# A change to a kernel

A Trainium2 kernel in raw Bass. Each change is traced through the code before it is run; then its result is given, and at the end why.

## The inputs

From the reference program:

~~~python
D_MODEL = 1024
BATCH = 1
SEQ = 1024
DEPTH = 2
DEC_BATCH = 1
DEC_SEQ = 32
PAST_LEN = 256
CHUNK = 64
Q_BLOCK = 128
N_A = (DEPTH + 1) // 2
N_B = DEPTH - N_A
PLE_DIM = 256
EPS = 1e-6
NEG = -1e30
H_A = 16
Q_RANK = 512
KV_RANK = 256
QK_NOPE = 64
QK_ROPE = 32
V_DIM = 64
ROPE_THETA = 10000.0
MLA_SCALE = (QK_NOPE + QK_ROPE) ** -0.5
H_B = 16
KV_H_B = 4
HD_B = 64
G_B = H_B // KV_H_B
FOX_SCALE = HD_B ** -0.5
FORGET_BIAS = 3.0
D_FF = ((8 * D_MODEL + 3 * 256 - 1) // (3 * 256)) * 256
kernel_name = "yoco_mla_fox_streaming_step"
_drawn_inputs = setup_inputs
def setup_inputs(seed: int = 0) -> dict:
    key = jax.random.key(seed)
    ks = iter(jax.random.split(key, 48))
    def nrm(shape, scale=1.0):
        return scale * jax.random.normal(next(ks), shape, jnp.float32)
    def gain(shape):
        return 1.0 + 0.05 * nrm(shape)
    d = D_MODEL
    return {
        "x_prompt": nrm((BATCH, SEQ, d)),
        "x_sample": nrm((DEC_BATCH, DEC_SEQ, d)),
        "p_prompt": nrm((DEPTH, BATCH, SEQ, PLE_DIM)),
        "p_sample": nrm((DEPTH, DEC_BATCH, DEC_SEQ, PLE_DIM)),
        "cache_ckv": nrm((N_A, DEC_BATCH, PAST_LEN, KV_RANK)),
        "cache_kr": nrm((N_A, DEC_BATCH, PAST_LEN, QK_ROPE)),
        "cache_k": nrm((DEC_BATCH, PAST_LEN, KV_H_B, HD_B)),
        "cache_v": nrm((DEC_BATCH, PAST_LEN, KV_H_B, HD_B)),
        "cache_logf": jax.nn.log_sigmoid(FORGET_BIAS + nrm((DEC_BATCH, PAST_LEN, H_B))),
        "w_dq": nrm((N_A, d, Q_RANK), d ** -0.5),
        "g_q": gain((N_A, Q_RANK)),
        "w_uq": nrm((N_A, Q_RANK, H_A * (QK_NOPE + QK_ROPE)), Q_RANK ** -0.5),
        "w_dkv": nrm((N_A, d, KV_RANK + QK_ROPE), d ** -0.5),
        "g_kv": gain((N_A, KV_RANK)),
        "w_uk": nrm((N_A, KV_RANK, H_A, QK_NOPE), KV_RANK ** -0.5),
        "w_uv": nrm((N_A, KV_RANK, H_A, V_DIM), KV_RANK ** -0.5),
        "w_oa": nrm((N_A, H_A * V_DIM, d), (H_A * V_DIM) ** -0.5),
        "g_shared": gain((d,)),
        "w_kb": nrm((d, KV_H_B * HD_B), d ** -0.5),
        "w_vb": nrm((d, KV_H_B * HD_B), d ** -0.5),
        "w_f": nrm((d, H_B), d ** -0.5),
        "b_f": FORGET_BIAS + 0.5 * nrm((H_B,)),
        "w_qb": nrm((N_B, d, H_B * HD_B), d ** -0.5),
        "w_ob": nrm((N_B, H_B * HD_B, d), (H_B * HD_B) ** -0.5),
        "g_mix_pre": gain((DEPTH, d)),
        "g_mix_post": gain((DEPTH, d)),
        "g_ffn_pre": gain((DEPTH, d)),
        "g_ffn_post": gain((DEPTH, d)),
        "w_gate": nrm((DEPTH, d, D_FF), d ** -0.5),
        "w_up": nrm((DEPTH, d, D_FF), d ** -0.5),
        "w_down": nrm((DEPTH, D_FF, d), D_FF ** -0.5),
        "w_ple": nrm((DEPTH, PLE_DIM, d), PLE_DIM ** -0.5),
        "g_ple_gate": gain((DEPTH, d)),
        "w_ple_gate": nrm((DEPTH, d, d), d ** -0.5),
        "g_ple_post": gain((DEPTH, d)),
    }
def setup_inputs(seed=0):
    import zlib
    import numpy as np
    out = dict(_drawn_inputs(seed))
    spreads = {}
    factors = {'g_ple_gate': 4.271}
    for name, (base, spread) in spreads.items():
        noise = np.random.default_rng([zlib.crc32(name.encode()), seed]).standard_normal(out[name].shape)
        drawn = base * np.exp(spread * noise) if base else spread * noise
        out[name] = __import__('jax').numpy.asarray(drawn.astype(out[name].dtype))
    for name, factor in factors.items():
        out[name] = (out[name] * factor).astype(out[name].dtype)
    return out
~~~

## The kernel

This version passes the check below. Parts that the changes do not touch are left out, as marked.

~~~python
from contextlib import ExitStack
import concourse.bass as bass
from concourse import mybir
F32 = mybir.dt.float32
F32R = mybir.dt.float32r
ACT = mybir.ActivationFunctionType
ALU = mybir.AluOpType
AX = mybir.AxisListType
P = 128
D = 1024
KD = D // P
SEQ, DEC, PAST = 1024, 32, 256
T = SEQ + DEC
TK = T + PAST
NB = 3
TB = T // NB
# ... lines 17 to 20 left out
Q_RANK, KV_RANK, NOPE, ROPE, VD = 512, 256, 64, 32, 64
KVH, HD = 4, 64
PLE = 256
F = 2816
NF = F // P
# ... lines 26 to 29 left out
LIN = [("dq", 4, "mix_pre0"), ("dkv", 2, "mix_pre0"), ("kr", 1, "mix_pre0"), ("uk", 2, None),
       ("uv", 2, None), ("uq", 8, "q"), ("oa", 8, None), ("ffn0", 3 * NF, "ffn_pre0"),
       ("pe0", 2, None), ("pg0", 8, "ple_gate0"),
       ("kb", 2, "shared"), ("wf", 1, "shared"), ("vb", 2, "shared_v"), ("qb", 8, "mix_pre1"),
       ("ob", 8, None), ("ffn1", 3 * NF, "ffn_pre1"), ("pe1", 2, None), ("pg1", 8, "ple_gate1")]
GAINS = ["mix_pre0", "q", "mix_post0", "ffn_pre0", "ffn_post0", "ple_gate0", "ple_post0", "shared",
# ... lines 36 to 54 stand in the diff
GROUP0 = {}
_at = 0
for _n, _c in GROUPS:
    GROUP0[_n] = _at
    _at += _c
LBANKS = 6
CHAIN = [("post", 0), ("post", 1), ("pre", 0), ("post", 2), ("pre", 1), ("pre", 2)]
NORMS = ([("s0", "pre", b) for b in range(NB)] + [("s1", "q", b) for b in range(NB)]
# ... lines 63 to 65 left out
NORM_AT = {n: i for i, n in enumerate(NORMS)}
# ... lines 67 to 95 left out
def chunk(c):
    s, i, k0, n = CHUNKS[c % (2 * HC)]
    last = k0 + n == (3 if i == 8 else i + 1)
    return s + c // (2 * HC) * PAIR, i, k0, n, last
def chunks_of(s):
    at = s // PAIR * 2 * HC
    return [at + c for c, x in enumerate(CHUNKS) if x[0] == s % PAIR]
# ... lines 103 to 108 stand in the diff
    return j * (2 * PER_UNIT[name]) + (GROUP0[name] + PER_UNIT[name] * (slot + 1))
HI_COUNT = [sum(n[1] != "post" for n in NORMS[:k + 1]) for k in range(len(NORMS))]
def build_program(nc, io):
    with ExitStack() as ctx:
        base = (nc.sbuf_base + 31) // 32 * 32
        end = nc.sbuf_usable_end
        def at(name, shape, dt, offset):
            n = 4
            for x in shape[1:]:
                n *= x
            n = (n + 31) // 32 * 32
            assert base + offset + n <= end, (name, base + offset + n - end)
            return nc.alloc_sbuf_tensor_at(name, shape, dt, offset=base + offset), offset + n
        res, o = at("residual", [P, KD, T], F32, 0)
        n_off = o
        nh, o = at("act_hi", [P, KD, T], F32R, o)
        nl, o = at("act_lo", [P, KD, T], F32R, o)
        cvh, _ = at("latent_hi", [P, 2, TK], F32R, n_off + 4 * T * 4)
        cvl, _ = at("latent_lo", [P, 2, TK], F32R, n_off + KD * T * 4 + 4 * T * 4)
# ... lines 128 to 132 left out
        scr = o
# ... lines 134 to 136 left out
        top = o
# ... lines 138 to 140 left out
        ident_r, o = at("ident_r", [P, P], F32R, o)
        mask_r, o = at("mask_r", [P, 2, P], F32R, o)
        epsc, o = at("eps_col", [P, 8], F32, o)
# ... lines 144 to 149 stand in the diff
        cc, o = at("cached_latent", [P, 2, PAST], F32, scr + 4 * (2 * KD * TB + 4 * TB))
        krf, o = at("rope_key", [ROPE, T], F32, o)
        assert o <= top
        krt, _ = at("rope_table_k", [2 * ROPE, T], F32, scr - 4 * T)
# ... lines 154 to 163 stand in the diff
        fe, o = at("forget_e", [H, T], F32, o)
        fu, o = at("forget_u", [H, T], F32, o)
        fl, o = at("forget_l", [H, T], F32, o)
# ... lines 167 to 186 left out
        ps = ctx.enter_context(nc.psum_tensor("ps", [P, 8, 512], F32))
        def sem(name):
            return ctx.enter_context(nc.semaphore(name))
        const_in = sem("const_in")
        ones_set = sem("ones_set")
# ... lines 192 to 198 stand in the diff
        lin_ev = sem("lin_ev")
        n_sq, n_mm, n_rt = sem("norm_squares"), sem("norm_sum"), sem("norm_root")
        n_rs, n_ap, n_hi, n_done = sem("norm_rstd"), sem("norm_applied"), sem("norm_hi"), sem("norm_done")
        kv_raw = sem("kv_raw")
        tab_in, cache_in, p_in = sem("tab_in"), sem("cache_in"), sem("p_in")
        cc_hi, cc_lo = sem("cc_hi"), sem("cc_lo")
        q_raw = sem("q_raw")
        kr_a, kr_done = sem("kr_products"), sem("kr_done")
        q_done = sem("q_done")
        st_out = [sem("st_out0"), sem("st_out1")]
        ckv_out, kr_out, lf_out, nck_out, y_out = (sem("ckv_out"), sem("kr_out"), sem("lf_out"),
                                                   sem("nck_out"), sem("y_out"))
        fg_rd, fu_rd, fd_rd = sem("ffn_gate_rd"), sem("ffn_up_rd"), sem("ffn_down_rd")
        f_sg, f_u, f_hi, f_lo, f_acc = (sem("ffn_silu"), sem("ffn_mul"), sem("ffn_hi_done"),
                                        sem("ffn_lo_done"), sem("ffn_acc"))
        p_hi, p_lo, g_mul = sem("ple_hi_done"), sem("ple_lo_done"), sem("gate_mul")
        fx_a, fx_v = sem("forget_act"), sem("forget_dve")
        at_raw, at_khi, at_split = sem("at_raw"), sem("at_split_hi"), sem("at_split")
# ... lines 217 to 227 left out
        def bank(g):
            return g % LBANKS
        kA, vA, qA, qB, nck = io["kA"], io["vA"], io["qA"], io["qB"], io["nck"]
        def turned(c, buf):
            _, i, _, n, _ = chunk(c)
# ... lines 233 to 236 left out
        def out_part(c, i, buf):
            _, tile, _, _, last = chunk(c)
# ... lines 239 to 245 left out
        def score_tile(tile):
            M = P if tile < 8 else DEC
# ... lines 248 to 252 left out
        def _(sp):
            def load_unit(name, slot, use, unit):
                if not (isinstance(use, int) and use == 0):
# ... lines 256 to 262 stand in the diff
            sp.dma_start(gains[:], io["gains"]).then_inc(const_in, 16)
            sp.dma_start(ident[:], io["ident"]).then_inc(const_in, 16)
            for b in range(NB):
                sp.dma_start(res[:, :, b * TB:(b + 1) * TB], io["xT"][:, :, b * TB:(b + 1) * TB]).then_inc(x_in[b], 16)
# ... lines 267 to 334 left out
            for r in range(2):
                rows = slice(NOPE + r * ROPE, NOPE + (r + 1) * ROPE)
                sp.dma_start(kraw[rows, 0:T], io["kr_out"]).then_inc(at_kr, 16)
                sp.dma_start(kraw[rows, T:TK], io["ckrT"]).then_inc(at_kr, 16)
            attn_loads(0, 0, True)
# ... lines 340 to 349 stand in the diff
                    load_unit(name, s, USED[name][s], u0 + s)
                with sp.Fori(0, NF - 1) as f:
                    for k, (s, df) in enumerate(((0, 1), (2, 0), (1, 1))):
                        load_unit(name, s, f + (USED[name][s] + df), f * 3 + (u0 + 2 + k))
# ... lines 354 to 363 stand in the diff
            fence(sp, "sp", 4)
            for name, j in (("wf", 0), ("vb", 0), ("vb", 1)):
                lin_load(name, j)
# ... lines 367 to 377 left out
            with sp.Fori(0, 4) as i:
                lin_load_pair("qb", i)
                for m in range(2):
                    sp.wait_ge(lin_ev, i * 6 + (GROUP0["qb"] + NB * (m + 1)))
# ... lines 382 to 404 left out
        def _(pool):
            LAST = {}
            def split(slot, use, gain, gained=None, free=None):
                raw = wraw[:, slot, :]
                pool.wait_ge(w_raw[slot], use * 16 + 16)
                if gain is not None:
                    g = gains[:, GAIN_AT[gain]:GAIN_AT[gain] + 8].unsqueeze(2).to_broadcast((P, 8, P))
                    raw8 = raw.rearrange("p (k m) -> p k m", k=8)
                    pool.tensor_tensor(raw8, raw8, g, ALU.mult).then_inc(w_gain[slot], 1)
                    pool.wait_ge(w_gain[slot], gained + 1)
                if free is not None:
                    pool.wait_ge(*free)
                pool.tensor_tensor(wh[:, slot, :], raw, ones[:, 0:1].to_broadcast((P, UW)), ALU.mult).then_inc(w_hi[slot], 1)
                pool.wait_ge(w_hi[slot], use + 1)
                pool.tensor_tensor(wl[:, slot, :], raw, wh[:, slot, :].bitcast(F32), ALU.subtract).then_inc(w_rdy[slot], 1)
            def lin_split(name, j, gain):
# ... lines 421 to 426 stand in the diff
                with pool.Fori(1, n) as i:
                    for s in range(2):
                        split(s, i + USED[name][s], gain, i + GAINED[name][s],
                              (lin_rd, (i - 1) * (2 * PER_UNIT[name]) + group_after(name, s, 0)))
                for s in range(2):
                    LAST[s] = (lin_rd, group_after(name, s, n - 1))
            def attn_split(layer, parity, h, first):
# ... lines 434 to 443 left out
                for hi, lo, raw, rows, n in parts:
                    one = (ones[0:rows, 0:1].to_broadcast((rows, n)) if n else
                           ones[:, 0:1].unsqueeze(2).to_broadcast((P, KT - 1, VD)))
                    last = pool.tensor_tensor(hi, raw, one, ALU.mult)
                last.then_inc(at_khi, 1)
                pool.wait_ge(at_khi, h + 1)
                for hi, lo, raw, rows, n in parts:
                    last = pool.tensor_tensor(lo, raw, hi.bitcast(F32), ALU.subtract)
# ... lines 452 to 468 left out
            for r in (slice(64, 96), slice(96, 128)):
                for b in range(2):
                    last = pool.tensor_tensor(kh[r, b, :], kraw[r, :], ones[r, 0:1].to_broadcast((ROPE, TK)), ALU.mult)
            last.then_inc(at_fix, 1)
            pool.wait_ge(at_fix, 1)
            for r in (slice(64, 96), slice(96, 128)):
                for b in range(2):
                    last = pool.tensor_tensor(kl[r, b, :], kraw[r, :], kh[r, b, :].bitcast(F32), ALU.subtract)
            last.then_inc(at_fix, 1)
            pool.wait_ge(at_fix, 2)
            for b in range(2):
                attn_split(0, b, b, True)
            with pool.Fori(1, H // 2) as i:
                for b in range(2):
# ... lines 483 to 489 stand in the diff
                for s in range(2):
                    split(s, u[s], gain, g[s], LAST[s])
                def tile(f, down_free):
                    split(0, f + (u[0] + 1), gain, f + (g[0] + 1), (fg_rd, f * 3 + (3 * f0 + 3)))
                    split(2, f + u[2], None, None, down_free)
                    split(1, f + (u[1] + 1), gain, f + (g[1] + 1), (fu_rd, f * 3 + (3 * f0 + 3)))
                tile(0, LAST.get(2))
                with pool.Fori(1, NF - 1) as f:
                    tile(f, (fd_rd, f * 24 + 24 * f0))
                split(2, u[2] + NF - 1, None, None, (fd_rd, 24 * (f0 + NF - 1)))
                LAST[0], LAST[1] = (fg_rd, 3 * (f0 + NF)), (fu_rd, 3 * (f0 + NF))
# ... lines 501 to 507 stand in the diff
            fence(pool, "pool", 4)
            lin_split("wf", 0, "shared")
# ... lines 510 to 513 left out
            for b in range(2):
                pool.memset(qh[HD:HD + 1, b, :].bitcast(F32), 1.0)
                last = pool.memset(ql[HD:HD + 1, b, :].bitcast(F32), 0.0)
            last.then_inc(at_fix, 1)
# ... lines 518 to 526 left out
        def _(pe):
# ... lines 528 to 531 left out
            def wcols(slot, c0, n):
                return wh[:, slot, c0:c0 + n], wl[:, slot, c0:c0 + n]
# ... lines 534 to 536 left out
            def lin_unit(g0, b0, slot, use, xh, xl, K, heads, M, blocks, first_waits=()):
                pe.wait_ge(w_rdy[slot], use + 1)
                n = 0
                for m in range(heads):
                    for b, (c, w) in enumerate(blocks):
                        if m == 0 and first_waits:
                            for s, v in first_waits[b]:
                                pe.wait_ge(s, v)
                        bank_free(g0 + n)
                        out = ps[0:M, (b0 + n) % LBANKS, 0:w]
                        for k in range(K):
                            ah, al = wcols(slot, (m * K + k) * P, M)
                            mm = three(out, ah, al, xh[:, k, c:c + w], xl[:, k, c:c + w], k == 0, k == K - 1)
                        n += 1
                        mm.then_inc(lin_rd, 1)
            TBL = [(b * TB, TB) for b in range(NB)]
# ... lines 553 to 559 left out
            def lin_loop(name, xh, xl, K=8, heads=1, waits=()):
                per = heads * NB
                for b in waits:
                    for s, v in b:
                        pe.wait_ge(s, v)
                with pe.Fori(0, 4) as i:
                    for s in range(2):
                        g = GROUP0[name] + s * per
                        lin_unit(i * (2 * per) + g, g, s, i + USED[name][s], xh, xl, K, heads, P, TBL)
            def norm(key, K):
                k = NORM_AT[key]
                pe.wait_ge(n_sq, k + 1)
                if k:
                    pe.wait_ge(n_rt, k)
                for j in range(K):
                    mm = nc.tensor.matmul(ps[:, 7, 0:TB], ones[:], sq[:, k % 2, j, :], start=(j == 0), stop=(j == K - 1))
                mm.then_inc(n_mm, 1)
# ... lines 577 to 582 stand in the diff
            for b in range(NB):
                norm(("s0", "pre", b), KD)
            lin_static("dq", nh, nl, waits=n_ready("s0"))
# ... lines 586 to 593 left out
            for half in range(2):
                pe.wait_ge(w_rdy[half], USED["uv"][half] + 1)
                for kt in range(KT):
# ... lines 597 to 599 left out
                    for k in range(2):
                        c = slice(kt * P, kt * P + rows)
                        bh, bl = wcols(half, k * 512, 512)
                        mm = three(ps[0:rows, bank(g), :], cvh[:, k, c], cvl[:, k, c], bh, bl, k == 0, k == 1)
# ... lines 604 to 606 left out
            def attn_pe(layer):
                rows = P if layer == 0 else HD + 1
                base_n = layer * H * STEPS
                def scores(pair_no, s, first):
# ... lines 611 to 616 left out
                    M = P if i < 8 else DEC
# ... lines 618 to 642 left out
                def turn(i, c, first):
                    s, tile, k0, n, _ = chunk(c)
                    M = P if tile < 8 else DEC
# ... lines 646 to 654 left out
                def pv(i, c, first):
# ... lines 656 to 662 left out
                    M = P if tile < 8 else DEC
# ... lines 664 to 667 left out
                    for j in range(n):
# ... lines 669 to 671 left out
                        mm = three(out, vh[0:kr, hp % 2, vt, :], vl[0:kr, hp % 2, vt, :], pth[0:kr, c % 2, j, 0:M],
# ... lines 673 to 695 left out
            attn_pe(0)
            fence(pe, "pe", 3)
            def ffn_pe(layer):
# ... lines 699 to 706 stand in the diff
                    if not (isinstance(f, int) and f == 0 and layer == 0 and d < 2):
                        pe.wait_ge(f_acc, f * 24 + (24 * f0 + d - 1))
# ... lines 709 to 753 stand in the diff
            for j in range(2):
                pe.wait_ge(w_rdy[j], USED["vb"][j] + 1)
            for tt in range(9):
# ... lines 757 to 759 left out
                for k in range(KD):
                    bh, bl = wcols(k // 4, (k % 4) * KVH * HD, KVH * HD)
                    c = slice(tt * P, tt * P + rows)
                    mm = three(ps[0:rows, bank(g), 0:KVH * HD], nh[:, k, c], nl[:, k, c], bh, bl, k == 0, k == KD - 1)
                mm.then_inc(lin_rd, 1)
            lin_loop("qb", nh, nl)
            fence(pe, "pe", 5)
# ... lines 767 to 774 stand in the diff
                act.wait_ge(lin_rd, g + 1)
                nc.scalar.activation(out, ps[0:rows, b, 0:w], func, **kw).then_inc(lin_ev, 1)
            SRC = {"q": (0, 4), "kv": (4, 2)}
            def squares(key, waits):
                k = NORM_AT[key]
                s, kind, b = key
                for sm, v in waits:
                    act.wait_ge(sm, v)
                if k >= 2:
                    act.wait_ge(n_done, k - 1)
                c = slice(b * TB, (b + 1) * TB)
                if kind == "pre":
                    src, K = res[:, :, c], KD
                elif kind == "post":
                    src, K = y[:, :, c], KD
                else:
                    k0, K = SRC[kind]
                    src = y[:, k0:k0 + K, c]
                nc.scalar.activation(sq[:, k % 2, 0:K, :], src, ACT.Square).then_inc(n_sq, 1)
            def rest(key, hi_waits=()):
                k = NORM_AT[key]
                s, kind, b = key
                width = {"q": Q_RANK, "kv": KV_RANK}.get(kind, D)
                act.wait_ge(n_mm, k + 1)
                if k >= 2:
                    act.wait_ge(n_rs, k - 1)
                nc.scalar.activation(rt[:, k % 2, :], ps[:, 7, 0:TB], ACT.Sqrt, bias=epsc[:, 0:1],
                                     scale=1.0 / width).then_inc(n_rt, 1)
                if kind != "post":
                    for sm, v in hi_waits:
                        act.wait_ge(sm, v)
                    act.wait_ge(n_ap, k + 1)
                    c = slice(b * TB, (b + 1) * TB)
                    if kind == "kv":
                        out, K = cvh[:, :, c], 2
                    elif kind == "q":
                        out, K = nh[:, 0:4, c], 4
                    else:
                        out, K = nh[:, :, c], KD
                    src = y[:, 6:8, c] if kind == "kv" else sq[:, k % 2, 0:K, :]
                    nc.scalar.activation(out, src, ACT.Copy).then_inc(n_hi, 1)
            def norms(keys, waits, hi_waits=()):
                last = None
                for key in keys:
                    squares(key, waits(key))
                    if last:
# ... lines 821 to 826 stand in the diff
                    if kind == "post":
                        return ready[b]
                    return [(n_done, NORM_AT[s, "post", b] + 1)]
                return waits
# ... lines 831 to 862 left out
            def attn_act(layer):
                base_n, base_c = layer * H * STEPS, layer * H * HC
                def exps(i, s, first):
                    tile = ORDER[s % STEPS]
                    M = P if tile < 8 else DEC
# ... lines 868 to 904 left out
            def ffn_act(layer):
                f0 = layer * NF
                def tile(f, par, first):
                    for b in range(NB):
                        act.wait_ge(fg_rd, f * 3 + (3 * f0 + b + 1))
                        if not (first and layer == 0):
                            act.wait_ge(f_lo, f * 3 + (3 * f0 + b - 2))
                        nc.scalar.activation(sg[:, b, :], ps[:, b, 0:TB], ACT.Silu).then_inc(f_sg, 1)
                    for b in range(NB):
                        act.wait_ge(f_u, f * 3 + (3 * f0 + b + 1))
                        if not first:
                            if not (isinstance(f, int) and f + f0 < 2):
                                act.wait_ge(fd_rd, f * 24 + (24 * f0 - 24))
                        nc.scalar.activation(hh[:, par, b * TB:(b + 1) * TB], sg[:, b, :], ACT.Copy).then_inc(f_hi, 1)
                tile(0, 0, True)
                tile(1, 1, False)
                with act.Fori(1, NF // 2) as i:
                    for par in range(2):
                        tile(i * 2 + par, par, False)
# ... lines 924 to 960 stand in the diff
                act.wait_ge(st_out[m], 16 * (4 + KT + 8))
                for b in range(NB):
                    g = GROUP0["kb"] + m * NB + b
# ... lines 964 to 968 left out
            act.wait_ge(lin_ev, GROUP0["wf"] + NB)
# ... lines 970 to 990 left out
        def _(dve):
            V = nc.vector
            def norm(key):
# ... lines 994 to 997 left out
                K = {"q": 4, "kv": 2}.get(kind, KD)
# ... lines 999 to 1055 left out
            def attention(layer):
                base_n, base_c = layer * H * STEPS, layer * H * HC
                def neg_max(i, s):
                    k, tile = s % STEPS, ORDER[s % STEPS]
                    M = P if tile < 8 else DEC
                    dve.wait_ge(at_s, i * PAIR + (base_n + s + 1))
                    V.tensor_reduce(nmx[0:M, k:k + 1], score_tile(tile), AX.X, ALU.max, negate=True).then_inc(at_nm, 1)
                def normalise(i, s):
                    k, tile = s % STEPS, ORDER[s % STEPS]
                    M = P if tile < 8 else DEC
# ... lines 1066 to 1098 left out
                pair(H // 2, False, True)
            def ffn(layer):
                f0 = layer * NF
# ... lines 1102 to 1109 stand in the diff
                        V.tensor_copy(y[:, m, c], ps[:, 6 + d % 2, 0:TB]).then_inc(f_acc, 1)
                    else:
                        V.tensor_tensor(y[:, m, c], ps[:, 6 + d % 2, 0:TB], y[:, m, c], ALU.add).then_inc(f_acc, 1)
                def tile(f, par, first, second=False):
                    for _, what, x in events:
                        c = slice(x * TB, (x + 1) * TB)
                        if what == "down":
                            if not first:
                                down(f - 1, x, second)
                        elif what == "mul":
                            dve.wait_ge(f_sg, f * 3 + (3 * f0 + x + 1))
                            dve.wait_ge(fu_rd, f * 3 + (3 * f0 + x + 1))
                            V.tensor_tensor(sg[:, x, :], ps[:, 3 + x, 0:TB], sg[:, x, :], ALU.mult).then_inc(f_u, 1)
                        else:
                            dve.wait_ge(f_hi, f * 3 + (3 * f0 + x + 1))
                            V.tensor_tensor(hl[:, par, c], sg[:, x, :], hh[:, par, c].bitcast(F32),
                                            ALU.subtract).then_inc(f_lo, 1)
                tile(0, 0, True)
                tile(1, 1, False, True)
                with dve.Fori(1, NF // 2) as i:
# ... lines 1130 to 1136 stand in the diff
                    norm((f"s{s0}", k, b))
                ffn(layer)
                for k, b in CHAIN:
# ... lines 1140 to 1155 stand in the diff
            def chained(ins):
                link[0] += 1
                ins.then_inc(fx_v, 1)
# ... lines 1159 to 1174 left out
            scan(slice(SEQ, T), fcum[:, TK - 1:TK])
            chained(V.tensor_scalar(fcum[:], fcum[:], -1.0, None, ALU.mult))
            fence(dve, "dve", 5)
# ... lines 1178 to 1184 stand in the diff
        r, c = m.shape
        return m.reshape(r // P, P, c // width, width).transpose(2, 1, 0, 3).reshape(c // width, P, -1)
    def packed(tiles, n):
# ... lines 1188 to 1198 left out
    def ffn(i):
# ... lines 1200 to 1220 left out
    for name, n, _ in LIN:
# ... lines 1222 to 1281 left out
    io = {n: nc.dram_tensor(n, a.shape, F32, kind="ExternalInput").ap() for n, a in arrays.items()}
    def dram(name, shape, kind="Internal"):
        io[name] = nc.dram_tensor(name, shape, F32, kind=kind).ap()
# ... lines 1285 to 1321 left out
~~~

## The check

Each version is built for the chip and then run in the instruction-level simulator with its race detector on. The run must end, and the outputs must be finite and agree with the reference within bounds. A version can fail by a data race, a semaphore race, a deadlock, NaN or inf, wrong values, a read of memory that it has not written, or a refusal by the build. The simulator fills memory that was never written with NaN and refuses most reads of bytes that still belong to an earlier tile.

## Change 1, to the kernel above

~~~diff
--- before.py
+++ after.py
@@ -36,19 +36,25 @@
          "shared_v", "shared_v2", "mix_pre1", "mix_post1", "ffn_pre1", "ffn_post1", "ple_gate1",
          "ple_post1", "kv", "bf"]
 GAIN_AT = {name: 8 * i for i, name in enumerate(GAINS)}
+BLOCKWISE = ("oa", "pg0", "ob", "pg1")
+def slot_of(name, u):
+    if name.startswith("ffn"):
+        return u % 3
+    return (0, 1, 0, 1, 0, 1, 2, 0)[u] if name in BLOCKWISE else u % 2
 def unit_places():
-    first, used, gained = {}, {}, {}
+    first, used, gained, uses = {}, {}, {}, {}
     at, use, gain = 0, [0, 0, 0], [0, 0, 0]
     for name, n, g in LIN:
         first[name], used[name], gained[name] = at, list(use), list(gain)
         at += n
         for u in range(n):
-            s = u % 3 if name.startswith("ffn") else u % 2
+            s = slot_of(name, u)
+            uses[name, u] = s, use[s], gain[s]
             use[s] += 1
-            if g is not None and s < 2:
+            if g is not None and not (name.startswith("ffn") and s == 2):
                 gain[s] += 1
-    return first, used, gained, at
-UNIT0, USED, GAINED, UNITS = unit_places()
+    return first, used, gained, at, uses
+UNIT0, USED, GAINED, UNITS, USES = unit_places()
 GROUPS = [("dq", 12), ("dkv", 6), ("kr", 3), ("uk", 8 * KB), ("uv", 2 * KT), ("uq", 48), ("oa", 24),
           ("pe0", 24), ("pg0", 24), ("kb", 6), ("wf", 3), ("vb", 9), ("qb", 24), ("ob", 24),
           ("pe1", 24), ("pg1", 24)]
@@ -103,6 +109,8 @@
 D_AT = [16 + (9 * d) // 2 for d in range(24)]
 PER_UNIT = {"dq": 3, "dkv": 3, "kr": 3, "uk": 4 * KB, "uv": KT, "uq": 6, "oa": 3, "pe0": 12, "pg0": 3,
             "kb": 3, "wf": 3, "vb": 9, "qb": 3, "ob": 3, "pe1": 12, "pg1": 3}
+def group_place(n):
+    return (n // NB, n % NB) if n < 5 * NB else (5 + n % NB, n // NB - 5)
 def group_after(name, slot, j):
     if name == "vb":
         return GROUP0[name] + 9
@@ -144,6 +152,7 @@
         sq, o = at("squares", [P, 2, KD, TB], F32, scr)
         rt, o = at("root", [P, 2, TB], F32, o)
         rs, o = at("rstd", [P, 2, TB], F32, o)
+        norm_end = o
         stg, o = at("stage", [P, 2, TK], F32, scr)
         cs, o = at("rope_table", [P, T], F32, o)
         assert o <= top
@@ -154,10 +163,11 @@
         hh, o = at("ffn_hi", [P, 2, T], F32R, scr)
         hl, o = at("ffn_lo", [P, 2, T], F32R, o)
         sg, o = at("ffn_act", [P, NB, TB], F32, o)
-        praw, o = at("ple_raw", [P, 2, T], F32, scr)
-        ph, o = at("ple_hi", [P, 2, T], F32R, o)
-        pl, o = at("ple_lo", [P, 2, T], F32R, o)
+        pl, o = at("ple_lo", [P, 2, T], F32R, scr)
         gt, o = at("gate", [P, 2, TB], F32, o)
+        assert o <= scr + 4 * KD * TB and NORM_AT["s3", "pre", 2] % 2 == NORM_AT["s6", "pre", 2] % 2 == 0
+        ph, o = at("ple_hi", [P, 2, T], F32R, scr + 4 * KD * TB)
+        praw, o = at("ple_raw", [P, 2, T], F32, norm_end)
         assert o <= top
         yo = scr - 4 * KD * T
         fz, o = at("forget_z", [H, T], F32, yo)
@@ -192,7 +202,7 @@
         const_r = sem("const_r")
         x_in = [sem(f"x_in{b}") for b in range(NB)]
         w_raw = [sem(f"w_raw{s}") for s in range(3)]
-        w_gain = [sem(f"w_gain{s}") for s in range(2)]
+        w_gain = [sem(f"w_gain{s}") for s in range(3)]
         w_hi = [sem(f"w_hi{s}") for s in range(3)]
         w_rdy = [sem(f"w_rdy{s}") for s in range(3)]
         lin_rd = sem("lin_rd")
@@ -256,7 +266,8 @@
                     sp.wait_ge(w_rdy[slot], use)
                 sp.dma_start(wraw[:, slot, :], io["units"][unit]).then_inc(w_raw[slot], 16)
             def lin_load(name, j):
-                load_unit(name, j % 2, USED[name][j % 2] + j // 2, UNIT0[name] + j)
+                slot, use, _ = USES[name, j]
+                load_unit(name, slot, use, UNIT0[name] + j)
             def lin_load_pair(name, i):
                 for s in range(2):
                     load_unit(name, s, i + USED[name][s], i * 2 + (UNIT0[name] + s))
@@ -340,10 +351,14 @@
             with sp.Fori(1, H) as h:
                 attn_loads(0, h, False)
             fence(sp, "sp", 3)
+            def blockwise_loads(name):
+                with sp.Fori(0, 2) as i:
+                    lin_load_pair(name, i)
+                for j in range(4, 8):
+                    lin_load(name, j)
             def tail_loads(layer):
-                name = ("oa", "ob")[layer]
-                with sp.Fori(0, 4) as i:
-                    lin_load_pair(name, i)
+                sp.dma_start(praw[:], io["pT"][layer]).then_inc(p_in, 16)
+                blockwise_loads(("oa", "ob")[layer])
                 name = f"ffn{layer}"
                 u0 = UNIT0[name]
                 for s in range(2):
@@ -354,10 +369,7 @@
                 load_unit(name, 2, USED[name][2] + NF - 1, u0 + 3 * NF - 1)
                 for j in range(2):
                     lin_load(f"pe{layer}", j)
-                sp.wait_ge(n_done, NORM_AT[f"s{3 + 3 * layer}", "pre", 2] + 1)
-                sp.dma_start(praw[:], io["pT"][layer]).then_inc(p_in, 16)
-                with sp.Fori(0, 4) as i:
-                    lin_load_pair(f"pg{layer}", i)
+                blockwise_loads(f"pg{layer}")
             tail_loads(0)
             for j in range(2):
                 lin_load("kb", j)
@@ -421,6 +433,12 @@
                 s = j % 2
                 split(s, USED[name][s] + j // 2, gain, GAINED[name][s] + j // 2, LAST.get(s))
                 LAST[s] = (lin_rd, group_after(name, s, j // 2))
+            def blockwise_splits(name, gain):
+                for j in range(8):
+                    slot, use, gained = USES[name, j]
+                    split(slot, use, gain, gained, LAST.get(slot))
+                    done = NB * (j + 1) if j < 5 else 5 * NB + 2 * NB + (j - 5) + 1
+                    LAST[slot] = (lin_rd, GROUP0[name] + done)
             def lin_split_loop(name, gain, n=4):
                 for s in range(2):
                     split(s, USED[name][s], gain, GAINED[name][s], LAST.get(s))
@@ -483,7 +501,7 @@
                     attn_split(0, b, i * 2 + b, False)
             fence(pool, "pool", 3)
             def tail_splits(layer):
-                lin_split_loop(("oa", "ob")[layer], None)
+                blockwise_splits(("oa", "ob")[layer], None)
                 name, gain = f"ffn{layer}", f"ffn_pre{layer}"
                 u, g = USED[name], GAINED[name]
                 f0 = layer * NF
@@ -501,7 +519,7 @@
                 LAST[2] = (fd_rd, 24 * (f0 + NF))
                 for j in range(2):
                     lin_split(f"pe{layer}", j, None)
-                lin_split_loop(f"pg{layer}", f"ple_gate{layer}")
+                blockwise_splits(f"pg{layer}", f"ple_gate{layer}")
             tail_splits(0)
             for j in range(2):
                 lin_split("kb", j, "shared")
@@ -577,6 +595,24 @@
             def norm_chain(s):
                 for kind, b in CHAIN:
                     norm((s, kind, b), KD)
+            def blockwise(name, xh, xl, s, waits=()):
+                for b in waits:
+                    for sm, v in b:
+                        pe.wait_ge(sm, v)
+                with pe.Fori(0, 2) as i:
+                    for slot in range(2):
+                        g = GROUP0[name] + slot * NB
+                        lin_unit(i * (2 * NB) + g, g, slot, i + USED[name][slot], xh, xl, 8, 1, P, TBL)
+                g = GROUP0[name] + 4 * NB
+                slot, use, _ = USES[name, 4]
+                lin_unit(g, g, slot, use, xh, xl, 8, 1, P, TBL)
+                for b in range(NB):
+                    for u in range(5, 8):
+                        g = GROUP0[name] + 5 * NB + b * NB + (u - 5)
+                        slot, use, _ = USES[name, u]
+                        lin_unit(g, g, slot, use, xh, xl, 8, 1, P, TBL[b:b + 1])
+                        if b and u == 5:
+                            norm((s, "post", b - 1), KD)
             def n_ready(s, kind="pre"):
                 return [[(n_done, NORM_AT[s, kind, b] + 1)] for b in range(NB)]
             pe.wait_ge(ones_set, 1)
@@ -699,8 +735,8 @@
                 name = f"ffn{layer}"
                 u = USED[name]
                 f0 = layer * NF
-                def down(f, par, d):
-                    m, b = d // NB, d % NB
+                def down(f, par, d, blocks_first=False):
+                    m, b = (d % KD, d // KD) if blocks_first else (d // NB, d % NB)
                     if d == 0:
                         pe.wait_ge(w_rdy[2], f + (u[2] + 1))
                         pe.wait_ge(f_lo, f * 3 + (3 * f0 + 3))
@@ -709,45 +745,62 @@
                     mm = three(ps[:, 6 + d % 2, 0:TB], wh[:, 2, m * P:(m + 1) * P], wl[:, 2, m * P:(m + 1) * P],
                                hh[:, par, b * TB:(b + 1) * TB], hl[:, par, b * TB:(b + 1) * TB], True, True)
                     mm.then_inc(fd_rd, 1)
-                def tile(f, par, first):
-                    n, d = 0, 0
-                    for slot, rd, freed in ((0, fg_rd, f_sg), (1, fu_rd, f_u)):
+                def products(f, slot, b, first=False, among=lambda n: None):
+                    rd, freed = ((fg_rd, f_sg), (fu_rd, f_u))[slot]
+                    if not (first and layer == 0):
+                        pe.wait_ge(freed, f * 3 + (3 * f0 + b - 2))
+                    for k in range(KD):
+                        xh, xl = nh[:, k, b * TB:(b + 1) * TB], nl[:, k, b * TB:(b + 1) * TB]
+                        ah, al = wcols(slot, k * P, P)
+                        for pas, (a, x) in enumerate(((ah, xh), (ah, xl), (al, xh))):
+                            mm = nc.tensor.matmul(ps[:, 3 * slot + b, 0:TB], a, x, start=(k == 0 and pas == 0),
+                                                  stop=(k == KD - 1 and pas == 2))
+                            if k == KD - 1 and pas == 2:
+                                mm.then_inc(rd, 1)
+                            among((slot * NB + b) * 3 * KD + 3 * k + pas + 1)
+                def first_tile():
+                    key = f"s{2 + 3 * layer}"
+                    norm((key, "pre", 0), KD)
+                    norm((key, "post", 2), KD)
+                    norm((key, "pre", 1), KD)
+                    for slot in range(2):
+                        pe.wait_ge(w_rdy[slot], u[slot] + 1)
+                    if layer == 0:
+                        pe.wait_ge(lin_ev, GROUP0["pe0"])
+                    else:
+                        pe.wait_ge(lin_ev, GROUP0["pe1"])
+                    for b in range(NB):
+                        if b == 1:
+                            norm((key, "pre", 2), KD)
+                        pe.wait_ge(n_done, NORM_AT[key, "pre", b] + 1)
+                        for slot in range(2):
+                            products(0, slot, b, True)
+                def tile(f, par):
+                    def among(n):
+                        if n in D_AT:
+                            down(f - 1, 1 - par, D_AT.index(n))
+                    for slot in range(2):
                         pe.wait_ge(w_rdy[slot], f + (u[slot] + 1))
                         for b in range(NB):
-                            if first and slot == 0:
-                                pe.wait_ge(n_done, NORM_AT[f"s{2 + 3 * layer}", "pre", b] + 1)
-                            if not (first and layer == 0):
-                                pe.wait_ge(freed, f * 3 + (3 * f0 + b - 2))
-                            for k in range(KD):
-                                xh, xl = nh[:, k, b * TB:(b + 1) * TB], nl[:, k, b * TB:(b + 1) * TB]
-                                ah, al = wcols(slot, k * P, P)
-                                for pas, (a, x) in enumerate(((ah, xh), (ah, xl), (al, xh))):
-                                    mm = nc.tensor.matmul(ps[:, 3 * slot + b, 0:TB], a, x, start=(k == 0 and pas == 0),
-                                                          stop=(k == KD - 1 and pas == 2))
-                                    if k == KD - 1 and pas == 2:
-                                        mm.then_inc(rd, 1)
-                                    n += 1
-                                    if not first and d < 24 and n == D_AT[d]:
-                                        down(f - 1, 1 - par, d)
-                                        d += 1
-                tile(0, 0, True)
-                tile(1, 1, False)
+                            products(f, slot, b, False, among)
+                first_tile()
+                tile(1, 1)
                 with pe.Fori(1, NF // 2) as i:
                     for par in range(2):
-                        tile(i * 2 + par, par, False)
+                        tile(i * 2 + par, par)
                 for d in range(24):
-                    down(NF - 1, (NF - 1) % 2, d)
+                    down(NF - 1, (NF - 1) % 2, d, True)
             def tail_pe(layer):
                 s0 = 2 + 3 * layer
-                lin_loop(("oa", "ob")[layer], nh, nl)
-                norm_chain(f"s{s0}")
+                blockwise(("oa", "ob")[layer], nh, nl, f"s{s0}")
                 ffn_pe(layer)
                 norm_chain(f"s{s0 + 1}")
                 pe.wait_ge(p_lo, layer + 1)
                 lin_static(f"pe{layer}", ph, pl, K=2, heads=4)
-                lin_loop(f"pg{layer}", nh, nl, waits=n_ready(f"s{s0 + 1}"))
+                blockwise(f"pg{layer}", nh, nl, f"s{s0 + 2}", waits=n_ready(f"s{s0 + 1}"))
             tail_pe(0)
-            norm_chain("s4")
+            for kind, b in CHAIN[2:]:
+                norm(("s4", kind, b), KD)
             fence(pe, "pe", 4)
             lin_static("kb", nh, nl)
             lin_static("wf", nh, nl, M=H)
@@ -767,8 +820,7 @@
             attn_pe(1)
             fence(pe, "pe", 6)
             tail_pe(1)
-            for b in range(NB):
-                norm(("s7", "post", b), KD)
+            norm(("s7", "post", 2), KD)
         @block.scalar
         def _(act):
             def take(g, b, out, rows, w, func=ACT.Copy, **kw):
@@ -821,6 +873,17 @@
                         rest(last, hi_waits)
                     last = key
                 rest(last, hi_waits)
+            def norms_among(keys, last_groups, waits):
+                last_groups(0)
+                squares(keys[0], waits(keys[0]))
+                last_groups(1)
+                rest(keys[0])
+                squares(keys[1], waits(keys[1]))
+                last_groups(2)
+                for before, key in zip(keys[1:], keys[2:]):
+                    squares(key, waits(key))
+                    rest(before)
+                rest(keys[-1])
             def chain_waits(ready):
                 def waits(key):
                     s, kind, b = key
@@ -924,37 +987,41 @@
             def tail_act(layer):
                 s0 = 2 + 3 * layer
                 name = ("oa", "ob")[layer]
-                with act.Fori(0, 4) as i:
+                with act.Fori(0, 2) as i:
                     for s in range(2):
                         for b in range(NB):
                             g = GROUP0[name] + s * NB + b
                             take(i * 6 + g, bank(g), y[:, i * 2 + s, b * TB:(b + 1) * TB], P, TB)
-                norms([(f"s{s0}", k, b) for k, b in CHAIN],
-                      chain_waits([[(lin_ev, GROUP0[name] + 24)]] * NB))
+                def last_groups(b):
+                    for n in range(12 if b == 0 else 15 + 3 * b, 18 + 3 * b):
+                        m, tb = group_place(n)
+                        take(GROUP0[name] + n, bank(GROUP0[name] + n), y[:, m, tb * TB:(tb + 1) * TB], P, TB)
+                norms_among([(f"s{s0}", k, b) for k, b in CHAIN], last_groups,
+                            chain_waits([[(lin_ev, GROUP0[name] + 18 + 3 * b)] for b in range(NB)]))
                 act.wait_ge(n_done, NORM_AT[f"s{s0}", "pre", 2] + 1)
                 ffn_act(layer)
                 norms([(f"s{s0 + 1}", k, b) for k, b in CHAIN],
-                      chain_waits([[(f_acc, 24 * NF * (layer + 1))]] * NB))
+                      chain_waits([[(f_acc, 24 * (NF * (layer + 1) - 1) + KD * (b + 1))] for b in range(NB)]))
                 act.wait_ge(p_in, 16 * (layer + 1))
+                act.wait_ge(n_done, NORM_AT[f"s{s0 + 1}", "pre", 1] + 1)
                 nc.scalar.activation(ph[:], praw[:], ACT.Copy).then_inc(p_hi, 1)
                 for m in range(8):
                     for b in range(NB):
                         g = GROUP0[f"pe{layer}"] + m * NB + b
                         take(g, bank(g), y[:, m, b * TB:(b + 1) * TB], P, TB)
-                def gates(i, first):
-                    for n in range(2 * NB):
+                def gates(i, first, groups=range(2 * NB)):
+                    for n in groups:
                         g = GROUP0[f"pg{layer}"] + n
                         if not (first and n < 2):
                             act.wait_ge(g_mul, i * 6 + (24 * layer + n - 1))
                         take(i * 6 + g, bank(g), gt[:, n % 2, :], P, TB, ACT.Sigmoid)
                 gates(0, True)
-                with act.Fori(1, 4) as i:
+                with act.Fori(1, 2) as i:
                     gates(i, False)
-                last = f"s{s0 + 2}"
-                if layer == 0:
-                    norms([(last, k, b) for k, b in CHAIN], chain_waits([[(g_mul, 24)]] * NB))
-                else:
-                    norms([(last, "post", b) for b in range(NB)], lambda key: [(g_mul, 48)])
+                chain = CHAIN if layer == 0 else [("post", b) for b in range(NB)]
+                norms_among([(f"s{s0 + 2}", k, b) for k, b in chain],
+                            lambda b: gates(0, False, range(12 if b == 0 else 15 + 3 * b, 18 + 3 * b)),
+                            chain_waits([[(g_mul, 24 * layer + 18 + 3 * b)] for b in range(NB)]))
             tail_act(0)
             fence(act, "act", 4)
             for m in range(2):
@@ -1102,8 +1169,8 @@
                 events = sorted([(p, "down", d) for d, p in enumerate(D_AT)]
                                 + [(72 + 24 * (b + 1), "mul", b) for b in range(NB)]
                                 + [(108 + 21 * b, "lo", b) for b in range(NB)])
-                def down(f, d, first):
-                    m, b = d // NB, d % NB
+                def down(f, d, first, blocks_first=False):
+                    m, b = (d % KD, d // KD) if blocks_first else (d // NB, d % NB)
                     c = slice(b * TB, (b + 1) * TB)
                     dve.wait_ge(fd_rd, f * 24 + (24 * f0 + d + 1))
                     if first:
@@ -1130,7 +1197,7 @@
                     for par in range(2):
                         tile(i * 2 + par, par, False)
                 for d in range(24):
-                    down(NF - 1, d, False)
+                    down(NF - 1, d, False, True)
             def tail(layer):
                 s0 = 2 + 3 * layer
                 for k, b in CHAIN:
@@ -1140,16 +1207,22 @@
                     norm((f"s{s0 + 1}", k, b))
                 dve.wait_ge(p_hi, layer + 1)
                 V.tensor_tensor(pl[:], praw[:], ph[:].bitcast(F32), ALU.subtract).then_inc(p_lo, 1)
-                with dve.Fori(0, 4) as i:
+                def gated(i, n):
+                    m, b = group_place(n)
+                    c = slice(b * TB, (b + 1) * TB)
+                    dve.wait_ge(lin_ev, i * 6 + (GROUP0[f"pg{layer}"] + n + 1))
+                    V.tensor_tensor(y[:, i * 2 + m, c], gt[:, n % 2, :], y[:, i * 2 + m, c], ALU.mult).then_inc(g_mul, 1)
+                with dve.Fori(0, 2) as i:
                     for n in range(2 * NB):
-                        c = slice((n % NB) * TB, (n % NB + 1) * TB)
-                        dve.wait_ge(lin_ev, i * 6 + (GROUP0[f"pg{layer}"] + n + 1))
-                        V.tensor_tensor(y[:, i * 2 + n // NB, c], gt[:, n % 2, :], y[:, i * 2 + n // NB, c],
-                                        ALU.mult).then_inc(g_mul, 1)
+                        gated(i, n)
+                for n in range(4 * NB, 24):
+                    gated(0, n)
+                    if n == 6 * NB + 2:
+                        norm((f"s{s0 + 2}", "post", 0))
             attention(0)
             fence(dve, "dve", 3)
             tail(0)
-            for k, b in CHAIN:
+            for k, b in CHAIN[1:]:
                 norm(("s4", k, b))
             fence(dve, "dve", 4)
             link = [0]
@@ -1178,7 +1251,7 @@
             attention(1)
             fence(dve, "dve", 6)
             tail(1)
-            for b in range(NB):
+            for b in range(1, NB):
                 norm(("s7", "post", b))
 def _weight_units(np, w):
     def cols(m, width=P):
~~~

### Trace

1. Hunks in order.
- `slot_of` and `USES`: oa, pg0, ob, pg1 use slots 0,1,0,1,0,1,2,0; gains are counted for slot 2.
- `group_place`: the order of 24 groups.
- `norm_end`, `pl`, `gt`, `ph`, `praw`: new offsets over `sq`.
- `w_gain`: a third semaphore.
- SP: `lin_load` through `USES`, `blockwise_loads`, and the praw DMA moved to the head of the tail.
- Pool: `blockwise_splits`.
- PE: `blockwise` with norms inside; `products`, `first_tile`, and a last `down` by blocks; bank 7 is shared with `norm`.
- ACT: `norms_among`, `last_groups`, gates on partial ranges, and `f_acc` thresholds per block.
- DVE: `down` by blocks, `gated`, and norms moved between products.

2. Weight slots. For oa with USED all u, the uses are slot 0: units 0,2,4,7; slot 1: 1,3,5; slot 2: 6. SP's loop of two trips loads units 0 to 3 with uses u+0 and u+1, then 4 to 7 come from `USES`. Pool's `done` is 3,6,9,12,15 for units 0 to 4 and 22,23,24 for 5 to 7. PE computes unit u of block 2 as group 15+6+(u-5), so unit 5 finishes at count 22. These agree. Unit 7 (slot 0) waits for lin_rd +15, and PE reaches that before it needs unit 7. No cycle.

3. Gains on slot 2. Is `w_gain[2]` counted right? pg0 unit 6 has gained 0 and waits for 1; the ffn passes `None` for slot 2 and is excluded from the count; pg1 unit 6 has gained 1 and waits for 2. Closed by `not (name.startswith("ffn") and s == 2)`.

4. Block order on ACT for oa. `last_groups(0)` takes n = 12..17, (1) takes 18..20, (2) takes 21..23. `group_place(15)` is (5,0), `group_place(18)` is (5,1). PE's group 15+3b+(u-5) is the same place. PE stops in norm post 0 after group 18; ACT needs only groups up to 17 for squares post 0. It runs on. Reads of y block b wait for lin_ev 18+3b, which is complete for that block.

5. Does norm pre 0 overwrite `nh` block 0 while PE still multiplies it? Post 0 squares wait for lin_ev 18, after every block 0 group. Pre 0 is derived from that. Closed for oa.

6. `first_tile`. Banks 0 to 5 are written by products after `pe.wait_ge(lin_ev, GROUP0["pe0"])`, so every oa group is evacuated. Bank 7 holds norm pre 2, and products of block 2 wait for its `n_done`; `down` touches bank 7 only from tile 1 on. Closed.

7. Early praw. `sq` is 2·8·352·4 = 22528 bytes from scr; `rt` and `rs` add 2816 each, so norm_end is scr+28160 and praw ends at scr+36608. hh is 0..8448, hl 8448..16896, sg 16896..21120. No overlap with the ffn. The value of `top` is in lines left out.

8. Last FFN tile, f = 21, par = 1. PE issues `down(NF - 1, 1, d, True)` with b = d // 8: block 0 for d 0..7, block 1 for 8..15, block 2 for 16..23. ACT now waits for post 0 on `24 * (NF * (layer + 1) - 1) + KD * (b + 1)`, which is 24·21+8 = 512 in layer 0. The former wait was 528, all downs. What did the former value protect? The next two steps answer.

9. Where do the squares land? `sq` and `hh` both start at scr. The assert makes NORM_AT of s3 pre 2 even; with CHAIN, post 0 is five places earlier, so its index is odd and it writes sq half 1, bytes 11264..22528. hl par 1 is 8448+4224 = 12672..16896, with block 1 at 14080..15488 and block 2 at 15488..16896. Downs 8 to 23 read `hl[:, par, b * TB:(b + 1) * TB]` there.
ACT's conditions for squares post 0 are f_acc 512 and n_done of an older norm. Neither covers PE's reads in downs 10..23: at f_acc 512, PE is only known to have finished about down 7. Even the opposite parity would fail, since half 0 covers hh par 1 (4224..8448). So ACT writes bytes that PE is still to read, with no semaphore between them. The engines have independent streams, so this is a data race, and the low parts for blocks 1 and 2 are overwritten as well.

10. Bank 7 at the same point. PE's down 23 writes bank 6+1 = 7 and waits only for f_acc base+22. PE then runs norm post 0 of s3, also in `ps[:, 7, 0:TB]` with start. Its waits are `n_sq` and `n_rt`. n_sq depends on f_acc base+8; DVE's read for down 23 raises f_acc to base+24 and nothing waits for it before the norm matmul. That is a second race: PE write against DVE read in one bank and quadrant, which the Trainium skill's PSUM page calls a collision that the hardware does not arbitrate.

11. Remaining places. ph occupies 11264..19712, written after n_done of pre 1; pre 2 is in half 0. pl 0..8448 is written by DVE after its own pre 2. Closed.

12. Gates in the pg0 tail. `gt` is 8448..11264, the last two rows (j = 6, 7) of sq half 0. In `norms_among` for s4, assuming s4 follows s3 in NORMS, post 0 is odd and post 1 even. ACT runs squares post 1 into half 0, then `last_groups(2)`: n = 21 writes `gt[:, 1, :]` at 9856..11264, which is j = 7. PE's norm post 1 comes after group 21 and reads j = 7; ACT waits only for lin_rd of group 21 and g_mul. No n_mm wait stands between. Another race, later in the run.

13. Weighing. The weight slots, group counts and gains hold, and no cycle was found. The first fault met is at the end of ffn0: squares post 0 into sq half 1 against PE's reads of hl, joined at once by bank 7. Missing order exists on every schedule; a race detector should report it before values are compared. The version is forecast to fail by a data race.

Verdict before the run: it fails with a data race (chance of passing: 3 in 100).

### Result

The version failed with a data race.

~~~text
RaceCondition: Single-core race (core 0)
WRITE(squares_64) without proper synchronization with prior op READ(ffn_lo_73) which is PE instruction #10027, but this WRITE is only synchronized with PE instructions through #10022.
Prior Instruction I-5598 :  PE Matmult out=[dt.float32@ps_set+3584:[[4096, 128], [1, 352]]] in=[dt.float32r@ffn_lo_73_set+1408:[[2112, 128], [1, 352]], dt.float32r@weight_hi_55_set+2176:[[3072, 128], [1, 128]]] start_tensor_calc=False stop_tensor_calc=False tile_size=(128, 128) tile_position=(0, 0) 
Current Instruction I-11672 : ACT Activation wait:S[norm_done]>=14 out=[dt.float32@squares_64_set+2816:[[5632, 128], [1, 2816]]] in=[dt.float32@sublayer_out_57_set:[[8448, 128], [1056, 8], [1, 352]], 0, 1, 0] func=ActivationFunctionType.Square  update:S[norm_squares]++1
~~~

## Trying a fix

Step 9 found this: `squares_64_set+2816` is half 1 of `sq`, `ffn_lo_73_set+1408` is `hl` parity 1, block 1; weight column 2176 and bank 7 give down 9. ACT must await all `fd_rd`. Steps 10 and 12 also need mending: bank 7 on PE, and `gt` over `sq`.

~~~diff
--- before.py
+++ after.py
@@ -165,5 +165,5 @@
         sg, o = at("ffn_act", [P, NB, TB], F32, o)
         pl, o = at("ple_lo", [P, 2, T], F32R, scr)
-        gt, o = at("gate", [P, 2, TB], F32, o)
+        gt, _ = at("gate", [P, 2, TB], F32, norm_end)
         assert o <= scr + 4 * KD * TB and NORM_AT["s3", "pre", 2] % 2 == NORM_AT["s6", "pre", 2] % 2 == 0
         ph, o = at("ple_hi", [P, 2, T], F32R, scr + 4 * KD * TB)
@@ -795,4 +795,5 @@
                 blockwise(("oa", "ob")[layer], nh, nl, f"s{s0}")
                 ffn_pe(layer)
+                pe.wait_ge(f_acc, 24 * NF * (layer + 1))
                 norm_chain(f"s{s0 + 1}")
                 pe.wait_ge(p_lo, layer + 1)
@@ -1002,5 +1003,6 @@
                 ffn_act(layer)
                 norms([(f"s{s0 + 1}", k, b) for k, b in CHAIN],
-                      chain_waits([[(f_acc, 24 * (NF * (layer + 1) - 1) + KD * (b + 1))] for b in range(NB)]))
+                      chain_waits([[(fd_rd, 24 * NF * (layer + 1)),
+                                    (f_acc, 24 * (NF * (layer + 1) - 1) + KD * (b + 1))] for b in range(NB)]))
                 act.wait_ge(p_in, 16 * (layer + 1))
                 act.wait_ge(n_done, NORM_AT[f"s{s0 + 1}", "pre", 1] + 1)
~~~

At `fd_rd` 528 or 1056 every down has read `hh` and `hl`, so the squares may overwrite them; `f_acc` still releases `y` by block. PE starts the norm in bank 7 only after DVE's last read. `gt` now lies over `praw`, whose readers finish before `p_lo` lets PE reach the gates, and adds no space. No wait closes a cycle. Left-out norm and fence lines are the remaining risk. Chance of passing: 85 in 100.

The patched version failed with a data race.

~~~text
RaceCondition: Single-core race (core 0)
WRITE(ple_lo_75) without proper synchronization with prior op READ(squares_64) which is DVE instruction #1537, but this WRITE is only synchronized with DVE instructions through #1536.
Prior Instruction I-14042 : DVE TensorTensor wait:S[norm_hi]>=15 out=[dt.float32r@act_lo_51_set+704:[[8448, 128], [1056, 8], [1, 352]]] in=[dt.float32@squares_64_set:[[5632, 128], [1, 2816]], dt.float32@act_hi_50_set+704:[[8448, 128], [1056, 8], [1, 352]]] op=AluOpType.subtract  update:S[norm_done]++1
Current Instruction I-14044 : DVE TensorTensor wait:S[ple_hi_done]>=1 out=[dt.float32r@ple_lo_75_set:[[2112, 128], [1, 2112]]] in=[dt.float32@ple_raw_78_set:[[2112, 128], [1, 2112]], dt.float32@ple_hi_77_set:[[2112, 128], [1, 2112]]] op=AluOpType.subtract  update:S[ple_lo_done]++1
~~~

### A second try, on top of the first

The first fault is gone: the run now passes the squares after ffn0, and another race that it hid shows. DVE writes `pl` (`ple_lo_75`) while its own read of `squares_64` has no completion wait. That read makes `act_lo` at +704, block 2, so it is s3 pre 2 in half 0. The changed line `pl, o = at("ple_lo", [P, 2, T], F32R, scr)` puts bytes 0 to 8448 over that half's 11264, and the `n_done` wait that stood before the praw DMA was removed. ACT awaits only pre 1, enough for `ph`; DVE's wait on `p_hi` therefore covers #1536, not #1537. Step 11 closed this on program order. DVE must await pre 2 itself; waiting there leaves the early praw load and ACT's `ph` copy as changed.

~~~diff
--- before.py
+++ after.py
@@ -1208,4 +1208,5 @@
                 for k, b in CHAIN:
                     norm((f"s{s0 + 1}", k, b))
+                dve.wait_ge(n_done, NORM_AT[f"s{s0 + 1}", "pre", 2] + 1)
                 dve.wait_ge(p_hi, layer + 1)
                 V.tensor_tensor(pl[:], praw[:], ph[:].bitcast(F32), ALU.subtract).then_inc(p_lo, 1)
~~~

The wait needs `n_done` 21 in layer 0 and the matching count in layer 1, raised by the very read that the message names, so `pl` is written after it. DVE has already issued that instruction, hence no cycle, and the next increment follows the wait. The other reused bytes, `ph`, `gt` and `y`, are ordered through semaphores, also within one engine. The left-out bodies of `norm` and `fence` remain the risk. Chance of passing: 87 in 100.

The patched version passed the check.

The run confirms both reported races are gone; the patched version was not run on a chip. The patch cures them. It gives up the overlap of the post 0 squares with downs 8 to 23, but keeps the block order. Nothing tested the `gt` move or PE's `f_acc` wait alone. "ACT awaits only pre 1" holds only for its waits on `n_done`: `rest` also has `act.wait_ge(n_ap, k + 1)` for pre 2. So the "therefore" before "covers #1536" does not follow from the wait on pre 1; the wait on `n_ap` is the likelier source, but DVE's `norm` is left out. The second forecast's trust in `norm` and `fence` rested on left-out lines.

## Why change 1 failed

The rule: a count of finished block 0 sums does not cover reads of other blocks in overlaid bytes. It follows from `f_acc` at 512 counting only downs 0 to 7 of the last tile while the squares overwrite what PE reads in downs 8 to 23. The replaced threshold of 528 waited for every down, and so protected both the operands and bank 7.

The second fault's rule: the check wants a wait or an explicit drain that covers the last reader of the bytes that an instruction overwrites, even when that reader is on its own engine. Before the change, SP waited for `n_done` of pre 2 before the `praw` load, and `p_in` and `p_hi` carried that order to DVE.

On the first fault a chip would be harmed: engines run unsynchronized, so PE could multiply squares in place of the low parts (not run). For the second fault nothing printed shows harm on a chip: it is a write after a read between two instructions of DVE's own in-order queue. The last wait may there do no more than satisfy the check.

The trace in hindsight. The forecast was right. Steps 8 and 9 decided it, with the exact buffers.

Step 1 is wrong to list `norm_end` and `praw` among the offsets over `sq`: as step 7 computes, both start at scr+28160, past the end of `sq`.

Step 9 is true but too narrow in "PE's reads in downs 10..23": downs 8 and 9 are uncovered as well, as its own "about down 7" implies.

Step 11's "Closed" for `pl` rests on DVE program order, and the first try's run refuted it: the checker wants a wait on `n_done` of pre 2. The patched version adds one.

Step 10's bank 7 fault is real in the code, though no run reported it; the patched version adds `pe.wait_ge(f_acc, 24 * NF * (layer + 1))`. Step 12's `gt` fault is likewise real and unreported, and `gt` moved to `norm_end`. Its guess that s4 follows s3 rests on left-out lines.

To carry over. When a wait is lowered from a whole product to one block, or removed, list every buffer overlaid on the bytes the released instruction writes, and every PSUM bank reused next. For each, check that the remaining waits still cover its last reader, also where that reader runs on the same engine.
